# A change to a kernel

A Trainium2 kernel in raw Bass for eight cores. Each change is traced through the code before it is run; then its result is given, and at the end why.

## The inputs

From the reference program:

~~~python
D_MODEL = 1024
BATCH = 16
SEQ = 2048
DEPTH = 2
DEC_BATCH = 128
DEC_SEQ = 8
PAST_LEN = 16384
PAGE_SIZE = 128
N_HEADS = 8
N_KV_HEADS = 2
HEAD_DIM = 64
GQA_GROUP = N_HEADS // N_KV_HEADS
ATTN_WIDTH = N_HEADS * HEAD_DIM
KV_WIDTH = N_KV_HEADS * HEAD_DIM
POOL_WINDOWS = (2, 4, 8, 16)
POOL_WIDTH = D_MODEL - ATTN_WIDTH
POOL_GROUP = POOL_WIDTH // len(POOL_WINDOWS)
POOL_HIST = max(POOL_WINDOWS) - 1
MIX_WIDTH = ATTN_WIDTH + POOL_WIDTH
IN_WIDTH = ATTN_WIDTH + 2 * KV_WIDTH + POOL_WIDTH
WINDOW = 128
BLOCK = WINDOW
ROT_DIM = HEAD_DIM // 4
ROPE_THETA = 500000.0
D_FF = 4 * D_MODEL
N_META = 16
RMS_EPS = 1e-5
kernel_name = "hymba_pool_swa_sink_hybrid_step"
def setup_inputs(seed: int = 0) -> dict:
    key = jax.random.key(seed)
    ks = jax.random.split(key, 17)
    n = lambda k, s, sc=1.0: jax.random.normal(k, s, jnp.float32) * sc
    return {
        "x_prompt": n(ks[0], (BATCH, SEQ, D_MODEL)),
        "x_sample": n(ks[1], (DEC_BATCH, DEC_SEQ, D_MODEL)),
        "cache_k": n(ks[2], (DEPTH, DEC_BATCH, WINDOW, N_KV_HEADS, HEAD_DIM)),
        "cache_v": n(ks[3], (DEPTH, DEC_BATCH, WINDOW, N_KV_HEADS, HEAD_DIM)),
        "state_pool": n(ks[4], (DEPTH, DEC_BATCH, POOL_HIST, POOL_WIDTH)),
        "meta_tokens": n(ks[5], (N_META, D_MODEL)),
        "ln1": 1.0 + n(ks[6], (DEPTH, D_MODEL), 0.02),
        "w_in": n(ks[7], (DEPTH, D_MODEL, IN_WIDTH), D_MODEL ** -0.5),
        "attn_sinks": n(ks[8], (DEPTH, N_HEADS), 0.5),
        "pool_w": n(ks[9], (DEPTH, len(POOL_WINDOWS), POOL_GROUP, POOL_GROUP), POOL_GROUP ** -0.5),
        "pool_scale": 1.0 + n(ks[10], (DEPTH, POOL_WIDTH), 0.1),
        "w_out": n(ks[11], (DEPTH, MIX_WIDTH, D_MODEL), MIX_WIDTH ** -0.5),
        "ln2": 1.0 + n(ks[12], (DEPTH, D_MODEL), 0.02),
        "w_up": n(ks[13], (DEPTH, D_MODEL, D_FF), D_MODEL ** -0.5),
        "w_down": n(ks[14], (DEPTH, D_FF, D_MODEL), D_FF ** -0.5),
        "ln_f": 1.0 + n(ks[15], (D_MODEL,), 0.02),
    }
~~~

## The kernel

This version passes the check below. Parts that the changes do not touch are left out, as marked.

~~~python
import contextlib
import numpy as np
import ml_dtypes
import concourse.bass as bass
import concourse.mybir as mybir
from concourse.bass_utils import run_bass_kernel_spmd
F32 = mybir.dt.float32
BF16 = mybir.dt.bfloat16
AF = mybir.ActivationFunctionType
ALU = mybir.AluOpType
AX = mybir.AxisListType
D = 1024
L = 2
NCORES = 8
SEQ = 2048
PAST = 16384
NEG = -30000.0
SCALE = 0.125
EPS = 1e-5
WINS = (2, 4, 8, 16)
NTOK = 16 + 2 * SEQ + 128
NH = 3
WR = 4
NP = 16
GROUPS = [
# ... lines 26 to 29 left out
AHEAD = 4.0
START = """
# ... lines 32 to 39 left out
UPB, DNB, ATB = (0, 1), (2, 3), (4, 5, 6, 7)
def _bf(a):
    return np.asarray(a, dtype=np.float32).astype(ml_dtypes.bfloat16)
# ... lines 43 to 84 left out
    def __init__(self, bank, k):
        self.bank, self.k = bank, k
class Tile:
    def __init__(self, n, g, kind, seq, r, col, kb):
        self.n, self.g, self.kind, self.seq, self.r, self.col, self.kb = n, g, kind, seq, r, col, kb
        self.l = g.l
        self.kv_only = kind == "M" and g.l == 1
        self.rope = 0 if kind == "M" else 17 if kind == "S" else 1 + r
        self.mask = 2 if kind == "M" else 1 if r == 0 else 0
        self.out = kind == "S" or (kind == "P" and r == 15)
        self.par = n % 2
        self.ring = 5 if kind == "M" else 6 if kind == "S" else None
        self.width = 16 if kind == "M" else 128
class Run:
    def __init__(self, seq, col, n, off, hist, tok, last):
        self.seq, self.col, self.n, self.off, self.hist, self.tok, self.last = seq, col, n, off, hist, tok, last
class Group:
    def __init__(self, i, l, m):
        self.i, self.l, self.m = i, l, m
        self.tiles, self.runs, self.blocks = [], [], []
        self.sample = None
        self.n = 0
        self.c0 = 16 if l == 1 and m == 0 else 0
        self.slot = i % NH
class Plan:
    def __init__(self):
        self.groups, self.tiles = [], []
# ... lines 112 to 119 left out
        self.use, self.end, self.steps = {}, {}, []
# ... lines 121 to 126 left out
    def add_group(self, l, m):
# ... lines 128 to 131 left out
        for s in GROUPS[l][m]:
            if s == "M":
                self.tile(g, "M", None, None, 0, 0)
                meta = True
                g.n = 16
            elif s == "S":
                g.sample = self.tile(g, "S", None, None, g.n, None)
                g.runs.append(Run("S", g.n, 128, None, None, 16 + 2 * SEQ, True))
                g.n += 128
            else:
# ... lines 142 to 144 left out
                for r in range(r0, r0 + k):
                    self.tile(g, "P", seq, r, g.n, blk + 1 + r - r0)
# ... lines 147 to 152 left out
    def tile(self, g, kind, seq, r, col, kb):
        t = Tile(len(self.tiles), g, kind, seq, r, col, kb)
        if kind == "P":
            t.ring = sum(1 for o in self.tiles if o.kind == "P") % 5
        t.left = next((o for o in self.tiles if o.l == t.l and o.kind == "P" and (o.seq, o.r) == (seq, (r or 0) - 1)), None)
        if kind == "P" and r == 0:
            t.left = next(o for o in self.tiles if o.l == t.l and o.kind == "M")
        self.tiles.append(t)
        g.tiles.append(t)
        return t
# ... lines 163 to 191 left out
    BANKS = {"rs": 1, "u": 1, "qkv": 2, "tr": 1, "trs": 2, "sc": 2, "pt": 1, "pv": 1, "op": 1, "fd": 2, "kc": 1, "ss": 1, "st": 1, "sv": 1, "sa": 1, "mc": 2, "mt": 1, "mv": 1}
    HELD = {"rs": "nx", "sc": "ex", "ss": "se", "mc": "mx"}
    def needs(self, st):
# ... lines 195 to 244 left out
        def after(o, s):
            if o is None:
                return []
            if o.kv_only:
                return [("tr", o)] if s[0] != "qkv" else [("qkv", o)]
            if o.kind == "S" and s[0] not in ("qkv",):
                return [("trs", o)] if s[0] == "tr" else [("sa", o, 3)]
            if o.kind == "M" and s[0] in ("sc", "ex", "nm", "pt", "pv"):
                return [({"sc": "mc", "ex": "mx", "nm": "mn", "pt": "mt", "pv": "mv"}[s[0]], o)]
            return [(s[0], o) + s[1:]]
# ... lines 255 to 291 left out
        T = st[2]
# ... lines 293 to 312 left out
        last = 0
# ... lines 314 to 349 left out
    def bank(self, b):
        self.nuse[b] += 1
        return Use(b, self.nuse[b] - 1)
    def choose(self, k, own=False):
        n = self.BANKS.get(k, 0)
        idle = [b for b in self.idle if b in ATB or own]
# ... lines 356 to 365 left out
    def first(self, st):
        return st[0] not in ("up", "dn") and (self.owner(st) == 0 or st == ("rs", self.groups[1], 1)) and ("up", 0) not in self.end
    def alone(self, st):
        return (st[1], st[2]) in ((self.groups[0], 1), (self.groups[-1], 3))
# ... lines 370 to 391 left out
        elif k in self.BANKS and st not in self.use:
# ... lines 393 to 423 left out
    def ready(self, st):
        when = self.could(st)
        return when is not None and when <= max(self.clock[self.cost(st)[0][0]], self.clock["pe"]) + 0.1
    def fill(self, slot):
        more = True
        while more:
# ... lines 430 to 442 left out
    def named(self, word):
        k, *at = word.split(".")
        at = [int(x) for x in at]
        if k in ("sq", "rs", "nx", "u", "w", "ws", "me", "ms", "op"):
            return (k, self.groups[at[0]], *at[1:])
        return (k, *at) if k in ("fd", "ps") else (k, self.tiles[at[0]], *at[1:])
    def start(self):
        for word in START.split():
            st = self.named(word)
            self.todo.remove(next(x for x in self.todo if x[2] == st))
            assert self.could(st) is not None, word
            self.put(st)
# ... lines 455 to 470 left out
    def owner(self, st):
        if st[0] == "ps":
            return 0
        if st[0] == "fd":
            return 0 if st[1] == 0 else len(GROUPS[0])
        return st[1].i if st[0] in ("sq", "rs", "nx", "u", "w", "ws", "me", "ms", "op") else st[1].g.i
# ... lines 477 to 509 left out
    def end_up(self, u):
        self.put(("up", u))
    def end_dn(self, s):
        self.put(("dn", s))
# ... lines 514 to 598 left out
def cast_in(i, q):
    return i <= stored_in(q)
def stored_in(q):
    return 1 + q % 2
def build_program():
    nc = bass.Bass("TRN2", target_bir_lowering=False)
    dt_in = lambda n, s, d=F32: nc.dram_tensor(n, list(s), d, kind="ExternalInput").ap()
    dt_out = lambda n, s: nc.dram_tensor(n, list(s), F32, kind="ExternalOutput").ap()
    dt_tmp = lambda n, s, d: nc.dram_tensor(n, list(s), d, kind="Internal").ap()
# ... lines 608 to 638 left out
    STEPS, groups, use = plan.steps, plan.groups, plan.use
    first_group = {0: groups[0], 1: groups[len(GROUPS[0])]}
    alone_norms = [(groups[0], 1), (groups[-1], 3)]
    stack = contextlib.ExitStack()
    def sb(name, shape, dt=F32):
        return stack.enter_context(nc.sbuf_tensor("s_" + name, list(shape), dt))
    def sbn(name, n, shape, dt=F32):
        return [sb("%s%d" % (name, i), shape, dt) for i in range(n)]
    def sem(name):
        return stack.enter_context(nc.semaphore(name))
    h_t = sbn("h", NH, [128, 8, 512])
# ... lines 650 to 659 left out
    onef_t = sb("onef", [128, 128])
    masks_t = sb("masks", [128, 6, 256], BF16)
    rope_t = sb("rope", [128, 18, 32])
    gain_t = sb("gain", [128, 5, 8])
# ... lines 664 to 670 left out
    sq_t = sbn("sq", 2, [128, 512])
    acc_t = sb("acc", [128, 512])
# ... lines 673 to 698 left out
    ps_all = stack.enter_context(nc.psum_tensor("ps_all", [128, 8, 512], F32))
    ps_t = [ps_all[:, i, :] for i in range(8)]
# ... lines 701 to 704 left out
    def P_of(t):
        return P_other if t.g.i == 0 and t.n % 2 else P_t[:]
    def qk_of(t):
        return qk_other if t.g.i == 0 and t.n % 2 else qk_t[:]
    qS_t = P_t[0:64, 4:8, :].rearrange("p h s -> p (h s)")
    kcT_t = PT_t[0:64, 4:8, :, :].rearrange("p h f t -> p (h f t)").rearrange("p (j k t) -> p j k t", j=4, k=2)
    FULL = [sem("full%d" % b) for b in range(8)]
    FREE = [sem("free%d" % b) for b in range(8)]
    D_H = [sem("d_h%d" % i) for i in range(NH)]
    D_H0 = [sem("d_h_first%d" % i) for i in range(4)]
    D_WUP = [sem("d_wup%d" % i) for i in range(WR)]
    D_WDN = [sem("d_wdn%d" % i) for i in range(WR)]
    C_WUP = [sem("c_wup%d" % i) for i in range(WR)]
    C_WDN = [sem("c_wdn%d" % i) for i in range(WR)]
    D_SUP = [sem("d_upstore%d" % i) for i in range(WR)]
    D_SDN = [sem("d_dnstore%d" % i) for i in range(WR)]
    D_CVT = [sem("d_cvt%d" % i) for i in range(2)]
    D_WIN = [[sem("d_win%d_%d" % (l, i)) for i in range(3)] for l in range(L)]
    D_WOUT = [sem("d_wout%d" % l) for l in range(L)]
    D_PW, D_ID, D_ONES, D_MASK, D_SMASK = sem("d_pw"), sem("d_ident"), sem("d_ones"), sem("d_masks"), sem("d_smasks")
    D_ROPE, D_PSC, D_SINK, D_GAIN, D_RC, D_SINKC = sem("d_rope"), sem("d_pscale"), sem("d_sinkb"), sem("d_gain"), sem("d_rcount"), sem("d_sinkc")
    D_KC = [sem("d_kc%d" % i) for i in range(2)]
    D_VC = [sem("d_vc%d" % i) for i in range(2)]
    D_HIST, D_NPS, D_NPP, D_KVF, D_OUT = sem("d_hist"), sem("d_nps"), sem("d_npp"), sem("d_kvf"), sem("d_out")
    A_SQ, A_LN, A_R, A_RL = sem("a_square"), sem("a_ln"), sem("a_rstd"), sem("a_relu")
    A_QK, A_SNK, A_SSNK, A_KVF = sem("a_qk_copied"), sem("a_sink_exp"), sem("a_s_sink_exp"), sem("a_kvf")
    V_X, V_RT, V_D, V_TM, V_KF, V_KP = sem("v_normed"), sem("v_ropet"), sem("v_pooled"), sem("v_meta_mean"), sem("v_kf"), sem("v_key_left")
    V_KM, V_KB, A_KT = sem("v_meta_keys"), sem("v_key_block"), sem("a_keys")
    V_MAX, V_NEG, V_SNK, V_DEN, V_RCP, V_P = sem("v_max"), sem("v_neg"), sem("v_sink"), sem("v_den"), sem("v_rcp"), sem("v_P")
    V_SMAX, V_SNEG, V_SSNK, V_SDEN, V_SRCP = sem("v_s_max"), sem("v_s_neg"), sem("v_s_sink"), sem("v_s_den"), sem("v_s_rcp")
    V_MSK, V_SMSK, V_SM = sem("v_mask"), sem("v_s_mask"), sem("v_s_m")
    V_NSINK, V_MMAX, V_MNEG, V_MSHIFT, V_MSUM = sem("v_neg_sink"), sem("v_meta_max"), sem("v_meta_neg"), sem("v_meta_shifted"), sem("v_meta_sum")
    V_MDEN, V_MRCP, V_MP, A_MSNK = sem("v_meta_den"), sem("v_meta_rcp"), sem("v_meta_P"), sem("a_meta_sink_exp")
    V_INIT, V_PW, V_ONES, E_SQ = sem("v_init"), sem("v_pw"), sem("v_ones"), sem("pe_summed")
    P_SUM, P_LO, P_C, P_W, P_INIT = sem("p_sum"), sem("p_lo"), sem("p_chain"), sem("p_window"), sem("p_init")
    def cvt_done(e, i):
        e.wait_ge(D_CVT[i % 2], 16 * (i // 2 + 1))
    def landed_up(p):
        return (C_WUP if cast_in(p // NP, p % NP) else D_WUP)[p % WR]
    def landed_dn(p):
        return (C_WDN if cast_in(p // NP, p % NP) else D_WDN)[p % WR]
    converts = [(win_d[:, k:k + 2], w_in[1, :, k:k + 2]) for k in range(0, 8, 2)]
    converts += [(wout_d[:, k:k + 2], w_out[1, :, k:k + 2]) for k in range(0, 8, 2)]
    for p_ in range(NP):
        converts.append((up_d[1, p_], w_up[1, p_]))
        converts.append((dn_d[1, p_], w_dn[1, p_]))
    def pooled_norms(g, w):
        return sum(1 for o in plan.norms[:g.norm[w]] if o not in alone_norms)
    def s_index(t, T):
        return 4 * t.l + T
    def norm_x(g):
        return x_t[g.i % 2]
    def x_done(e, g, w, k):
        if k < 7:
            e.wait_ge(V_X, 7 * g.norm[w] + k + 1)
        else:
            u = use["rs", g, w][0]
            e.wait_ge(FREE[u.bank], u.k + 1)
# ... lines 763 to 768 left out
    def ordinal(*st):
        return nth[st]
    def pe_program(pe):
        def claim(u):
            if u.k:
                pe.wait_ge(FREE[u.bank], u.k)
        def free(u):
            pe.wait_ge(FREE[u.bank], u.k + 1)
        def up(U):
# ... lines 778 to 783 left out
            for k in range(8):
                if U % 32 == 0:
                    x_done(pe, g, 2, k)
                r = pe.matmul(ps_t[u.bank][:, 0:g.n - g.c0], lhsT=wup_t[p % WR][:, k, (i % 2) * 128:(i % 2) * 128 + 128],
                              rhs=x[:, k, g.c0:g.n], start=(k == 0), stop=(k == 7))
            r.then_inc(FULL[u.bank], 1)
        def dn(S):
            g, c, p = groups[S // 32], S % 8, S // 2
            u = use["dn", S][0]
            if S % 2 == 0:
                pe.wait_ge(landed_dn(p), plan.dma["wd", p])
            if c == 0:
                for i in (6, 7):
                    free(use["up", S + i][0])
            claim(u)
            for fc in range(8):
                r = pe.matmul(ps_t[u.bank][:, 0:g.n - g.c0], lhsT=wdn_t[p % WR][:, fc, (c % 2) * 128:(c % 2) * 128 + 128],
                              rhs=aT_t[S // 8 % 2][:, fc, 0:g.n - g.c0], start=(fc == 0), stop=(fc == 7))
            r.then_inc(FULL[u.bank], 1)
        def sums(g, w, c):
            u, m = use["rs", g, w][0], g.norm[w]
            if c == 0:
                claim(u)
                pe.wait_ge(V_ONES, 1)
            pe.wait_ge(A_SQ, 8 * m + c + 1)
            r = pe.matmul(ps_t[u.bank][:, 0:g.n], lhsT=onef_t[:], rhs=sq_t[c % 2][:, 0:g.n], start=(c == 0), stop=(c == 7))
            r.then_inc(E_SQ if c < 7 else FULL[u.bank], 1)
        def rs(g, w):
            u = use["rs", g, w][0]
            pe.wait_ge(P_LO, pooled_norms(g, w) + 1)
            if pooled_norms(g, w) == 0:
                pe.wait_ge(D_ONES, 16)
            claim(u)
            pe.matmul(ps_t[u.bank][:, 0:g.n], lhsT=ones_t[:], rhs=hi_t[:, 0:g.n], start=True, stop=False)
            pe.matmul(ps_t[u.bank][:, 0:g.n], lhsT=ones_t[:], rhs=lo_t[:, 0:g.n], start=False, stop=True).then_inc(FULL[u.bank], 1)
        def uproj(g, f):
            u = use["u", g, f][0]
            if g.m == 0 and f == 0:
                pe.wait_ge(D_WIN[g.l][2], 16)
            x_done(pe, g, 1, 7)
            claim(u)
            for k in range(8):
                r = pe.matmul(ps_t[u.bank][:, 0:g.n], lhsT=win_t[:, k, 768 + f * 128:896 + f * 128], rhs=norm_x(g)[:, k, 0:g.n], start=(k == 0), stop=(k == 7))
            r.then_inc(FULL[u.bank], 1)
        def qkv(t):
            g = t.g
            for u, c0, c1 in ((use["qkv", t][0], 0, 512), (use["qkv", t][1], 512, 768)):
                claim(u)
                for k in range(8):
                    if t is g.tiles[0] and c0 == 0:
                        x_done(pe, g, 1, k)
                        if g.m == 0 and k % 4 == 0:
                            pe.wait_ge(D_WIN[g.l][k // 4], 16)
                    r = pe.matmul(ps_t[u.bank][:, 0:c1 - c0], lhsT=norm_x(g)[:, k, t.col:t.col + 128], rhs=win_t[:, k, c0:c1], start=(k == 0), stop=(k == 7))
                r.then_inc(FULL[u.bank], 1)
        def tr(t):
            u = use["tr", t][0]
            if t is plan.tiles[0]:
                pe.wait_ge(D_ID, 16)
            free(use["qkv", t][1])
            claim(u)
            out = ps_t[u.bank].bitcast(BF16)
            for c in range(5):
                r = pe.transpose(out=out[:, c * 128:(c + 1) * 128], in_=qk_of(t)[:, c * 128:(c + 1) * 128], identity=ident_t[:])
            r.then_inc(FULL[u.bank], 1)
        def trs(t):
            ua, ub = use["trs", t]
            free(use["qkv", t][1])
            claim(ua)
            out = ps_t[ua.bank].bitcast(BF16)
            for hh in range(8):
                r = pe.transpose(out=out[0:64, hh * 128:(hh + 1) * 128], in_=qk_t[:, hh * 64:(hh + 1) * 64], identity=ident_t[:])
            r.then_inc(FULL[ua.bank], 1)
            claim(ub)
            out = ps_t[ub.bank].bitcast(BF16)
            pe.transpose(out=out[0:64, 0:128], in_=qk_t[:, 512:576], identity=ident_t[:])
            pe.transpose(out=out[0:64, 128:256], in_=qk_t[:, 576:640], identity=ident_t[:]).then_inc(FULL[ub.bank], 1)
# ... lines 861 to 880 left out
        def ptr(t, h):
            u = use["pt", t, h][0]
            pe.wait_ge(V_P, ordinal("nm", t, h) + 1)
            claim(u)
            out = ps_t[u.bank].bitcast(BF16)
            for h4 in range(4):
                for hf in range(2):
                    c = (h4 * 2 + hf) * 128
                    r = pe.transpose(out=out[:, c:c + 128], in_=P_of(t)[:, h * 4 + h4, hf * 128:(hf + 1) * 128], identity=ident_t[:])
            r.then_inc(FULL[u.bank], 1)
# ... lines 891 to 904 left out
        def meta_ptr(t):
            u = use["mt", t][0]
            pe.wait_ge(V_MP, 1)
            claim(u)
            out = ps_t[u.bank].bitcast(BF16)
            for hh in range(8):
                r = pe.transpose(out=out[0:16, hh * 128:(hh + 1) * 128], in_=P_meta[:, hh, :], identity=ident_t[:])
            r.then_inc(FULL[u.bank], 1)
        def meta_pv(t):
            u = use["mv", t][0]
            free(use["mt", t][0])
            claim(u)
            for kv in range(2):
                r = pe.matmul(ps_t[u.bank][kv * 64:(kv + 1) * 64, 0:64].rearrange("p (c t) -> p c t", c=4), lhsT=v_t[t.ring][0:16, kv * 64:(kv + 1) * 64],
                              rhs=PT_meta[0:16].rearrange("p (c k) t -> p k c t", k=2)[:, kv], start=True, stop=True, tile_position=(0, kv * 64))
            r.then_inc(FULL[u.bank], 1)
        def values(t):
            return v_t[t.left.ring], v_t[t.ring]
        def pv(t):
            u = use["pv", t][0]
            for h in range(2):
                free(use["pt", t, h][0])
            claim(u)
            for hf, v in enumerate(values(t)):
                for kv in range(2):
                    r = pe.matmul(ps_t[u.bank][kv * 64:(kv + 1) * 64, :].rearrange("p (c t) -> p c t", c=4), lhsT=v[:, kv * 64:(kv + 1) * 64],
                                  rhs=PT_t[:].rearrange("p (c k) f t -> p k f c t", k=2)[:, kv, hf], start=(hf == 0), stop=(hf == 1),
                                  tile_position=(0, kv * 64))
            r.then_inc(FULL[u.bank], 1)
# ... lines 934 to 953 left out
        def fold(l, f):
            if f == 0:
                pe.wait_ge(D_WOUT[l], 16)
                pe.wait_ge(V_PW, 4 * (l + 1))
            for hf, u in enumerate(use["fd", l, f]):
                claim(u)
                pe.matmul(ps_t[u.bank], lhsT=pw_t[:, f, :], rhs=wout_t[:, 4 + f, hf * 512:(hf + 1) * 512], start=True, stop=True).then_inc(FULL[u.bank], 1)
        def kc(t, T):
            u = use["kc", t, T][0]
            pe.wait_ge(D_KC[T % 2], 16 * (s_index(t, T) // 2 + 1))
            claim(u)
            out = ps_t[u.bank].bitcast(BF16)
            for j_ in range(4):
                for kv in range(2):
                    c = (j_ * 2 + kv) * 128
                    r = pe.transpose(out=out[0:64, c:c + 128], in_=kc_t[T % 2][:, j_, kv * 64:(kv + 1) * 64], identity=ident_t[:])
            r.then_inc(FULL[u.bank], 1)
# ... lines 971 to 985 left out
        def st(t, T):
            u = use["st", t, T][0]
            free(use["ss", t, T][0])
            claim(u)
            out = ps_t[u.bank].bitcast(BF16)
            for kv in range(2):
                for hf in range(2):
                    c = (kv * 2 + hf) * 128
                    r = pe.transpose(out=out[:, c:c + 128], in_=P_t[:, (T % 2) * 2 + kv, hf * 128:(hf + 1) * 128], identity=ident_t[:])
            r.then_inc(FULL[u.bank], 1)
# ... lines 996 to 1009 left out
        def sa(t, T):
            u = use["sa", t, T][0]
            free(use["sv", t, T][0])
            claim(u)
            pe.transpose(out=ps_t[u.bank].bitcast(BF16)[:, 0:128], in_=a_t[:, (T % 2) * 128:(T % 2) * 128 + 128], identity=ident_t[:]).then_inc(FULL[u.bank], 1)
# ... lines 1015 to 1058 left out
    def act_program(act):
        def copy(out, in_):
            return act.activation(out=out, in_=in_, func=AF.Copy)
        def filled(u):
            act.wait_ge(FULL[u.bank], u.k + 1)
        def freed(u):
            act.wait_ge(FREE[u.bank], u.k + 1)
        def square(g, w, c):
            m = g.norm[w]
            if w == 1 and g.i == 0 and c % 2 == 0:
                act.wait_ge(D_H0[c // 2], 32 * len(g.runs))
            elif w == 1 and c == 0:
                act.wait_ge(D_H[g.slot], g.h_in)
            elif w == 2:
                freed(use["op", g, c][0])
            elif w == 3:
                freed(use["dn", 32 * g.i + 24 + c][0])
            q = pooled_norms(g, w)
            if (g, w) in alone_norms:
                d = alone_norms.index((g, w))
                if c >= 2:
                    act.wait_ge(E_SQ, 7 * d + c - 1)
                elif m:
                    act.wait_ge(P_SUM, 7 * q)
            elif c >= 2:
                act.wait_ge(P_SUM, 7 * q + max(1, c - 2))
            elif q:
                act.wait_ge(P_SUM, 7 * q - 1 + c)
            act.activation(out=sq_t[c % 2][:, 0:g.n], in_=h_t[g.slot][:, c, 0:g.n], func=AF.Square).then_inc(A_SQ, 1)
        def rstd(g, w):
            u, m = use["rs", g, w][0], g.norm[w]
            filled(u)
            r = ps_t[u.bank][:, 0:g.n]
            act.activation(out=r, in_=r, func=AF.Ln, bias=eps_t[:, 0:1], scale=1.0 / D).then_inc(A_LN, 1)
            act.wait_ge(A_LN, m + 1)
            act.activation(out=r, in_=r, func=AF.Exp, scale=-0.5).then_inc(A_R, 1)
        def uproj(g, f):
            u = use["u", g, f][0]
            filled(u)
            o = ("w", g, f - 1) if f else ("w", groups[g.i - 1], 3) if g.i else None
            if o:
                act.wait_ge(V_D, plan.nw[o] + 1)
            else:
                act.wait_ge(P_INIT, 2)
            for run in g.runs:
                src = ps_t[u.bank][:, run.col:run.col + run.n]
                if run.seq == "S":
                    if g.l == 1 and f == 0:
                        act.wait_ge(D_NPS, 16)
                    r = copy(us_t[:, f, 240:368].rearrange("p (i s) -> p s i", s=16), src.rearrange("p (s i) -> p s i", s=16))
                else:
                    r = copy(ux_t[:, run.off + 16:run.off + 16 + run.n], src)
            r.then_inc(FREE[u.bank], 1)
        def qkv(t):
            u0, u1 = use["qkv", t]
            filled(u0)
            copy(qk_of(t)[:, 0:512], ps_t[u0.bank])
            filled(u1)
            copy(qk_of(t)[:, 512:640], ps_t[u1.bank][:, 0:128])
            if t.out:
                if t.o > 1:
                    act.wait_ge(D_KVF, t.kvf_before)
                copy(kvf_t[:], ps_t[u1.bank][:, 0:256]).then_inc(A_KVF, 1)
            copy(v_t[t.ring][:], ps_t[u1.bank][:, 128:256]).then_inc(A_QK, 1)
        def tr(t):
            if t.kv_only:
                return
            u = use["tr", t][0]
            if t.kind == "M":
                act.wait_ge(V_KM, 1)
            else:
                if copied[t.n]:
                    act.wait_ge(V_KB, sum(copied[:t.n + 1]))
                filled(u)
                copy(kT_t[:, t.kb, :], ps_t[u.bank].bitcast(BF16)[:, 512:640]).then_inc(A_KT, 1)
            copy(qT_t[t.par][:].rearrange("p c t -> p (c t)"), ps_t[u.bank].bitcast(BF16)[:, 0:512]).then_inc(FREE[u.bank], 1)
        def exps(t, h):
            sT = st_t[t.par]
# ... lines 1137 to 1143 left out
            for c2 in range(2):
                for kv, u in enumerate(use["sc", t, h]):
# ... lines 1146 to 1148 left out
                    if c2 == 1:
                        r.then_inc(FREE[u.bank], 1)
            act.activation(out=sT[:, 40 + h * 4:44 + h * 4], in_=sT[:, 32 + h * 4:36 + h * 4], func=AF.Exp).then_inc(A_SNK, 1)
        def pT(t):
            u = use["pt", t, 0][0]
            filled(u)
            copy(PT_t[:, 0:4, :, :].rearrange("p h f t -> p (h f t)"), ps_t[u.bank].bitcast(BF16)).then_inc(FREE[u.bank], 1)
        def pv(t):
            u = use["pv", t][0]
            filled(u)
            copy(mix_t[:, 0:4, t.col:t.col + 128], ps_t[u.bank].rearrange("p (c t) -> p c t", c=4)).then_inc(FREE[u.bank], 1)
        def meta_exps(t):
            sT = st_t[t.par]
            act.wait_ge(V_MSHIFT, 2)
            for kv, u in enumerate(use["mc", t]):
                act.activation(out=P_meta.rearrange("p (c k) s -> p k c s", k=2)[:, kv], in_=ps_t[u.bank][:, 0:64].rearrange("p (c k) -> p c k", c=4),
                               func=AF.Exp).then_inc(FREE[u.bank], 1)
            act.activation(out=sT[:, 40:48], in_=sT[:, 32:40], func=AF.Exp).then_inc(A_MSNK, 1)
        def meta_pT(t):
            u = use["mt", t][0]
            filled(u)
            copy(PT_meta[0:16], ps_t[u.bank].bitcast(BF16)[0:16, :].rearrange("p (h t) -> p h t", h=8)[:, :, 0:16]).then_inc(FREE[u.bank], 1)
        def meta_pv(t):
            u = use["mv", t][0]
            filled(u)
            copy(mix_t[:, 0:4, 0:16], ps_t[u.bank][:, 0:64].rearrange("p (c t) -> p c t", c=4)).then_inc(FREE[u.bank], 1)
        def up(U):
            g, i = groups[U // 32], U % 8
            u = use["up", U][0]
            filled(u)
            x = ps_t[u.bank][:, 0:g.n - g.c0]
            act.activation(out=x, in_=x, func=AF.Relu).then_inc(A_RL, 1)
            if i == 0 and U >= 16:
                filled(use["dn", U - 9][0])
            act.wait_ge(A_RL, U + 1)
            act.activation(out=aT_t[U // 8 % 2][:, i, 0:g.n - g.c0], in_=x, func=AF.Square).then_inc(FREE[u.bank], 1)
        def fold(l, f):
            u = use["fd", l, f][0]
            filled(u)
            copy(wout_t[:, 4 + f, 0:512], ps_t[u.bank]).then_inc(FREE[u.bank], 1)
            if l == 0:
                u = use["fd", l, f][1]
                filled(u)
                copy(wout_t[:, 4 + f, 512:1024], ps_t[u.bank]).then_inc(FREE[u.bank], 1)
        def kc(t, T):
            u = use["kc", t, T][0]
            filled(u)
            copy(kcT_t.rearrange("p j k t -> p (j k t)"), ps_t[u.bank].bitcast(BF16)[0:64, :]).then_inc(FREE[u.bank], 1)
        def se(t, T):
            c = s_index(t, T)
            u = use["ss", t, T][0]
            sT = sts_t[T % 2]
            act.wait_ge(V_SSNK, c + 1)
            for kv in range(2):
                r = act.activation(out=P_t[:, (T % 2) * 2 + kv, :], in_=ps_t[u.bank][:, kv * 256:kv * 256 + 256], func=AF.Exp,
                                   bias=sT[:, 4 + kv:5 + kv], scale=SCALE, accum_out=sT[:, 6 + kv:7 + kv])
            r.then_inc(FREE[u.bank], 1)
            act.activation(out=sT[:, 10:12], in_=sT[:, 8:10], func=AF.Exp).then_inc(A_SSNK, 1)
        def st(t, T):
            u = use["st", t, T][0]
            filled(u)
            copy(PT_t[:, (T % 2) * 2:(T % 2) * 2 + 2, :, :].rearrange("p h f t -> p (h f t)"), ps_t[u.bank].bitcast(BF16)[:, 0:512]).then_inc(FREE[u.bank], 1)
        def sa(t, T):
            u = use["sa", t, T][0]
            filled(u)
            dst = mix_t[:, 0:4, t.col + 32 * T:t.col + 32 * T + 32]
            copy(dst.rearrange("p h (j i) -> p h j i", j=4),
                 ps_t[u.bank].bitcast(BF16)[:, 0:128].rearrange("p (j h i) -> p h j i", j=4, h=4)).then_inc(FREE[u.bank], 1)
        act.dma_start(out=ones_t[:], in_=ones_d).then_inc(D_ONES, 16)
        act.dma_start(out=ident_t[:], in_=ident_d).then_inc(D_ID, 16)
        act.dma_start(out=gain_t[:], in_=gain_d).then_inc(D_GAIN, 16)
        act.wait_ge(V_INIT, 1)
        act.activation(out=warm_t[:], in_=eps_t[:], func=AF.Square)
# ... lines 1222 to 1253 left out
            elif k == "st":
                st(s[1], s[2])
            elif k == "sa":
                sa(s[1], s[2])
    def dve_program(dve):
        early_scores = 2 * sum(1 for t in plan.tiles if t.g.i == 0 and t.kind == "P")
        def filled(u):
            dve.wait_ge(FULL[u.bank], u.k + 1)
        def times(out, in_, scalar):
            return dve.tensor_scalar(out=out, in0=in_, scalar1=scalar, scalar2=None, op0=ALU.mult)
        def normed(g, w, c):
            u, m = use["rs", g, w][0], g.norm[w]
            if c == 0:
                dve.wait_ge(A_R, m + 1)
                if m == 0:
                    dve.wait_ge(D_GAIN, 16)
                if w == 1 and g.i >= 2:
                    filled(use["up", 32 * (g.i - 1) - 1][0])
                if w == 2:
                    for b in [use["qkv", t][1] for t in g.tiles] + [use["u", g, f][0] for f in range(4)]:
                        filled(b)
            h = h_t[g.slot][:, c, 0:g.n]
            out = h if w == 3 else norm_x(g)[:, c, 0:g.n]
            i = 4 if w == 3 else 2 * g.l + w - 1
            r = dve.scalar_tensor_tensor(out=out, in0=h, scalar=gain_t[:, i, c:c + 1], in1=ps_t[u.bank][:, 0:g.n], op0=ALU.mult, op1=ALU.mult)
            if c < 7:
                r.then_inc(V_X, 1)
            else:
                r.then_inc(FREE[u.bank], 1)
        def mean(g, f):
            sums = (pa_t, pb_t)[f % 2]
            dve.wait_ge(P_W, plan.nw["w", g, f] + 1)
            if f == 0 and g.i:
                filled(use["op", groups[g.i - 1], 7][0])
            runs = [run for run in g.runs if run.seq != "S"]
            for run in runs:
                o, n, c = run.off + 16, run.n, run.col
                if run.hist == "zero" and g.l == 0:
                    if f == 0:
                        dve.wait_ge(D_RC, 16)
                    dve.tensor_tensor(out=tm_t[:], in0=sums[:, o:o + 16], in1=rc_t[:, f, :], op=ALU.mult).then_inc(V_TM, 1)
                    dve.wait_ge(V_TM, f + 1)
                    dve.tensor_tensor(out=mix_t[:, 4 + f, c:c + 16], in0=tm_t[:], in1=ux_t[:, o:o + 16], op=ALU.subtract)
# ... lines 1297 to 1300 left out
        def mean_s(g, f):
            sums = (pa_t, pb_t)[f % 2]
            dve.wait_ge(P_W, plan.nw["ws", g, f] + 1)
            c = g.sample.col
            dve.scalar_tensor_tensor(out=mix_t[:, 4 + f, c:c + 128].rearrange("p (s i) -> p i s", s=16),
                                     in0=sums[:, 240:368].rearrange("p (i s) -> p i s", s=16), scalar=1.0 / WINS[f],
                                     in1=us_t[:, f, 240:368].rearrange("p (i s) -> p i s", s=16), op0=ALU.mult, op1=ALU.subtract).then_inc(V_D, 1)
        def rope(t):
            u0, u1 = use["qkv", t]
# ... lines 1310 to 1321 left out
            dve.tensor_tensor(out=tA[:], in0=x3[:, :, 0:16], in1=cc, op=ALU.mult)
            dve.tensor_tensor(out=tB[:, :, 0:8], in0=x3[:, :, 8:16], in1=ns, op=ALU.mult).then_inc(V_RT, 1)
            dve.tensor_tensor(out=tB[:, :, 8:16], in0=x3[:, :, 0:8], in1=psn, op=ALU.mult).then_inc(FREE[u0.bank], 1)
            dve.wait_ge(FREE[u0.bank], u0.k + 1)
            dve.tensor_tensor(out=qk_of(t).rearrange("p (h d) -> p h d", h=10)[:, :, 0:16], in0=tA[:], in1=tB[:], op=ALU.add).then_inc(FREE[u1.bank], 1)
# ... lines 1327 to 1351 left out
        def keys_s(t):
            ua, ub = use["trs", t]
            filled(ua)
            src = ps_t[ua.bank].bitcast(BF16)
            for kv in range(2):
                r = dve.tensor_copy(out=qS_t[:, kv * 512:(kv + 1) * 512].rearrange("p (s h i) -> p h s i", s=16, h=4),
                                    in_=src[0:64, :].rearrange("p (h g s i) -> p g h s i", h=4, g=2, s=16)[:, kv])
            r.then_inc(FREE[ua.bank], 1)
            filled(ub)
            dve.tensor_copy(out=kS_t[:].rearrange("p h t -> p (h t)"), in_=ps_t[ub.bank].bitcast(BF16)[0:64, 0:256]).then_inc(FREE[ub.bank], 1)
        def scores(t, h):
# ... lines 1363 to 1379 left out
            dve.wait_ge(V_MAX, 2 * n + 2)
            dve.scalar_tensor_tensor(out=sT[:, 16 + c0:20 + c0], in0=sT[:, c0:c0 + 4], scalar=-SCALE, in1=negsink, op0=ALU.mult, op1=ALU.min).then_inc(V_NEG, 1)
            dve.wait_ge(V_NEG, n + 1)
            dve.tensor_tensor(out=sT[:, 32 + c0:36 + c0], in0=sink, in1=sT[:, 16 + c0:20 + c0], op=ALU.add).then_inc(V_SNK, 1)
        def meta_scores(t):
# ... lines 1385 to 1387 left out
            dve.wait_ge(D_SINK, 16)
            dve.tensor_scalar(out=sinkn_t[:], in0=sinkb_t[:], scalar1=-1.0, scalar2=None, op0=ALU.mult).then_inc(V_NSINK, 1)
            for kv, u in enumerate(us):
                filled(u)
# ... lines 1392 to 1394 left out
            dve.wait_ge(V_NSINK, 1)
            dve.scalar_tensor_tensor(out=sT[:, 16:24], in0=sT[:, 0:8], scalar=-SCALE, in1=negsink, op0=ALU.mult, op1=ALU.min).then_inc(V_MNEG, 1)
            dve.wait_ge(V_MNEG, 1)
            dve.tensor_tensor(out=sT[:, 32:40], in0=sink, in1=sT[:, 16:24], op=ALU.add)
            for kv, u in enumerate(us):
                x = ps_t[u.bank][:, 0:64].rearrange("p (c k) -> p c k", c=4)
                shift = sT[:, 16:24].rearrange("p (c k) -> p k c", k=2)[:, kv].unsqueeze(2).to_broadcast([128, 4, 16])
                dve.scalar_tensor_tensor(out=x, in0=x, scalar=SCALE, in1=shift, op0=ALU.mult, op1=ALU.add).then_inc(V_MSHIFT, 1)
        def meta_normalise(t):
            sT = st_t[t.par]
            dve.wait_ge(A_MSNK, 1)
            for u in use["mc", t]:
                dve.wait_ge(FREE[u.bank], u.k + 1)
            dve.tensor_reduce(out=sT[:, 24:32], in_=P_meta, axis=AX.X, op=ALU.add).then_inc(V_MSUM, 1)
            dve.wait_ge(V_MSUM, 1)
            dve.tensor_tensor(out=sT[:, 48:56], in0=sT[:, 40:48], in1=sT[:, 24:32], op=ALU.add).then_inc(V_MDEN, 1)
            dve.wait_ge(V_MDEN, 1)
            dve.reciprocal(out=sT[:, 56:64], in_=sT[:, 48:56]).then_inc(V_MRCP, 1)
            dve.wait_ge(V_MRCP, 1)
            dve.tensor_tensor(out=P_meta, in0=P_meta, in1=sT[:, 56:64].unsqueeze(2).to_broadcast([128, 8, 16]), op=ALU.mult).then_inc(V_MP, 1)
        def normalise(t, h):
            n = ordinal("nm", t, h)
            sT = st_t[t.par]
            c0 = 4 * h
            dve.wait_ge(A_SNK, ordinal("ex", t, h) + 1)
            dve.tensor_tensor(out=sT[:, 48 + c0:52 + c0], in0=sT[:, 40 + c0:44 + c0], in1=sT[:, 24 + c0:28 + c0], op=ALU.add).then_inc(V_DEN, 1)
            dve.wait_ge(V_DEN, n + 1)
            dve.reciprocal(out=sT[:, 56 + c0:60 + c0], in_=sT[:, 48 + c0:52 + c0]).then_inc(V_RCP, 1)
            dve.wait_ge(V_RCP, n + 1)
            for hh in range(c0, c0 + 4):
                r = times(P_of(t)[:, hh, :], P_of(t)[:, hh, :], sT[:, 56 + hh:57 + hh])
            r.then_inc(V_P, 1)
        def pT(t):
            u = use["pt", t, 1][0]
            filled(u)
            dve.tensor_copy(out=PT_t[:, 4:8, :, :].rearrange("p h f t -> p (h f t)"), in_=ps_t[u.bank].bitcast(BF16)).then_inc(FREE[u.bank], 1)
        def add_h(g, c, u):
            h = h_t[g.slot][:, c, g.c0:g.n]
            filled(u)
            dve.tensor_tensor(out=h, in0=h, in1=ps_t[u.bank][:, 0:g.n - g.c0], op=ALU.add).then_inc(FREE[u.bank], 1)
        def scale_pool(l):
            dve.wait_ge(D_PW, 16 * (l + 1))
            if l == 0:
                dve.wait_ge(D_PSC, 16)
            for i in range(4):
                times(pw_t[:, i, :], pw_t[:, i, :], pscale_t[:, l * 4 + i:l * 4 + i + 1]).then_inc(V_PW, 1)
        def fold(l, f):
            if l == 0:
                return
            u = use["fd", l, f][1]
            filled(u)
            dve.tensor_copy(out=wout_t[:, 4 + f, 512:1024], in_=ps_t[u.bank]).then_inc(FREE[u.bank], 1)
        def ss(t, T):
# ... lines 1448 to 1459 left out
            dve.wait_ge(V_SMAX, c + 1)
            dve.scalar_tensor_tensor(out=sT[:, 2:4], in0=sT[:, 0:2], scalar=SCALE, in1=sc, op0=ALU.mult, op1=ALU.max).then_inc(V_SM, 1)
            dve.wait_ge(V_SM, c + 1)
            dve.tensor_scalar(out=sT[:, 4:6], in0=sT[:, 2:4], scalar1=-1.0, scalar2=None, op0=ALU.mult).then_inc(V_SNEG, 1)
            dve.wait_ge(V_SNEG, c + 1)
            dve.tensor_tensor(out=sT[:, 8:10], in0=sc, in1=sT[:, 4:6], op=ALU.add).then_inc(V_SSNK, 1)
        def st(t, T):
            c = s_index(t, T)
            sT = sts_t[T % 2]
            dve.wait_ge(A_SSNK, c + 1)
            dve.tensor_tensor(out=sT[:, 12:14], in0=sT[:, 10:12], in1=sT[:, 6:8], op=ALU.add).then_inc(V_SDEN, 1)
            dve.wait_ge(V_SDEN, c + 1)
            dve.reciprocal(out=sT[:, 14:16], in_=sT[:, 12:14]).then_inc(V_SRCP, 1)
        def sv(t, T):
            u = use["sv", t, T][0]
            filled(u)
            dve.wait_ge(V_SRCP, s_index(t, T) + 1)
            dve.tensor_tensor(out=a_t[:, (T % 2) * 128:(T % 2) * 128 + 128].rearrange("p (k d) -> p k d", k=2),
                              in0=ps_t[u.bank][:, 0:128].rearrange("p (k d) -> p k d", k=2),
                              in1=sts_t[T % 2][:, 14:16].unsqueeze(2).to_broadcast([128, 2, 64]), op=ALU.mult).then_inc(FREE[u.bank], 1)
        dve.memset(eps_t[:], EPS).then_inc(V_INIT, 1)
        dve.memset(onef_t[:], 1.0).then_inc(V_ONES, 1)
        dve.wait_ge(V_INIT, 1)
        for s in STEPS:
# ... lines 1484 to 1522 left out
    def pool_program(pool):
        chain = [0]
        def link(op):
            op.then_inc(P_C, 1)
            chain[0] += 1
        def linked():
            pool.wait_ge(P_C, chain[0])
        def add(out, a, b):
            return pool.tensor_tensor(out=out, in0=a, in1=b, op=ALU.add)
        windows = [0]
        first_sample = next(t for t in plan.tiles if t.kind == "S")
        def pooled():
            if windows[0]:
                pool.wait_ge(V_D, windows[0])
        def squares(g, w, c):
            m = g.norm[w]
            q = pooled_norms(g, w)
            if c == 0 or (g, w) in alone_norms:
                return
            pool.wait_ge(A_SQ, 8 * m + c + 1)
            acc = acc_t[:, 0:g.n]
            if c == 1:
                add(acc, sq_t[0][:, 0:g.n], sq_t[1][:, 0:g.n]).then_inc(P_SUM, 1)
            else:
                pool.wait_ge(P_SUM, 7 * q + c - 1)
                add(acc, acc, sq_t[c % 2][:, 0:g.n]).then_inc(P_SUM, 1)
            if c == 7:
                if q:
                    u = use[("rs",) + plan.norms[m - 1]][0]
                    pool.wait_ge(FULL[u.bank], u.k + 1)
                pool.wait_ge(P_SUM, 7 * q + 7)
                link(pool.tensor_copy(out=hi_t[:, 0:g.n], in_=acc))
                linked()
                pool.tensor_tensor(out=lo_t[:, 0:g.n], in0=acc, in1=hi_t[:, 0:g.n], op=ALU.subtract).then_inc(P_LO, 1)
        def double(u, n, f, unit, first, done):
            src = u
            lo = first
            for i in range(f + 1):
                step = unit << i
                lo += step
                dst = (pa_t, pb_t)[i % 2]
                linked()
                op = add(dst[:, lo:n], src[:, lo:n], src[:, lo - step:n - step])
                if i == f:
                    op.then_inc(done, 1)
                else:
                    link(op)
                src = dst
        def window(g, f):
            u = use["u", g, f][0]
            pool.wait_ge(FREE[u.bank], u.k + 1)
            pooled()
            ux = ux_t
            runs = [run for run in g.runs if run.seq != "S"]
            for run in runs:
                src = {"zero": uz_t[:, 1:16], "prev": uh_t[:, f, 1:16], "meta": um_t[:, f, 1:16]}[run.hist]
                link(pool.tensor_copy(out=ux[:, run.off + 1:run.off + 16], in_=src))
                linked()
            for run in runs:
                end = run.off + 16 + run.n
                tail = ux[:, end - 15:end]
                if run.last:
                    if g.l and f == 0:
                        pool.wait_ge(D_NPP, 32)
                    pool.tensor_copy(out=un_t[run.seq][:, f, :], in_=tail)
                else:
                    link(pool.tensor_copy(out=uh_t[:, f, 1:16], in_=tail))
                if run.hist == "zero":
                    link(pool.tensor_copy(out=um_t[:, f, 1:16], in_=ux[:, run.off + 17:run.off + 32]))
            double(ux, runs[-1].off + 16 + runs[-1].n, f, 1, 1, P_W)
            windows[0] += 1
        def window_s(g, f):
            if f == 0:
                pool.wait_ge(D_HIST, 16 * (g.l + 1))
            pooled()
            double(us_t[:, f, :], 368, f, 16, 0, P_W)
            windows[0] += 1
        def load_up(p):
            if p >= WR:
                u = use["up", 2 * (p - WR) + 1][0]
                pool.wait_ge(FULL[u.bank], u.k + 1)
                if ("su", p - WR) in plan.dma:
                    pool.wait_ge(D_SUP[p % WR], plan.dma["su", p - WR])
            pool.dma_start(out=wup_t[p % WR][:].rearrange("p k n -> p (k n)"), in_=w_up[0, p % NP]).then_inc(landed_up(p), 16)
        def load_dn(p):
            if p >= WR:
                u = use["dn", 2 * (p - WR) + 1][0]
                pool.wait_ge(FULL[u.bank], u.k + 1)
                if ("sd", p - WR) in plan.dma:
                    pool.wait_ge(D_SDN[p % WR], plan.dma["sd", p - WR])
            pool.dma_start(out=wdn_t[p % WR][:].rearrange("p k n -> p (k n)"), in_=w_dn[0, p % NP]).then_inc(landed_dn(p), 16)
# ... lines 1614 to 1619 left out
        pool.dma_start(out=win_t[:, :, 768:1280], in_=w_in[0, :, :, 768:1280]).then_inc(D_WIN[0][2], 16)
        pool.wait_ge(P_INIT, 2)
        pool.wait_ge(D_H[groups[1].slot], groups[1].h_in)
        pool.dma_start(out=pw_t[:], in_=pool_w[0]).then_inc(D_PW, 16)
        pool.dma_start(out=wout_t[:], in_=w_out[0]).then_inc(D_WOUT[0], 16)
        for p in range(WR):
            load_up(p)
            load_dn(p)
        for s in STEPS:
            k = s[0]
            if k == "sq":
                squares(s[1], s[2], s[3])
            elif k == "w":
                window(s[1], s[2])
            elif k == "ws":
                window_s(s[1], s[2])
            elif k == "wu" and cast_in(s[1] // NP, s[1] % NP):
                load_up(s[1])
            elif k == "wd" and cast_in(s[1] // NP, s[1] % NP):
                load_dn(s[1])
            elif k == "cvt":
                if s[1] == 0:
                    u = use["fd", 0, 3][1]
                    pool.wait_ge(FULL[u.bank], u.k + 1)
                    pool.dma_start(out=pw_t[:], in_=pool_w[1]).then_inc(D_PW, 16)
# ... lines 1645 to 1657 left out
    def sp_program(sp):
        def load(g, c):
# ... lines 1660 to 1664 left out
            if c == 0:
                for run in g.runs:
                    if g.l == 1:
                        for o in groups[:len(GROUPS[0])]:
                            if any(r.tok < run.tok + run.n and run.tok < r.tok + r.n for r in o.runs):
                                sp.wait_ge(D_H[o.slot], o.h_out)
                if g.h_free:
                    sp.wait_ge(D_H[g.slot], g.h_free)
            src = hm_d if g.l else xT_d
            for run in g.runs:
                sp.dma_start(out=h_t[g.slot][:, c, run.col:run.col + run.n], in_=src[:, c, run.tok:run.tok + run.n]).then_inc(D_H[g.slot] if g.i else D_H0[c // 2], 16)
        def keep(g, c):
            u = use["dn", 32 * g.i + 24 + c][0]
            sp.wait_ge(FREE[u.bank], u.k + 1)
            for run in g.runs:
                sp.dma_start(out=hm_d[:, c, run.tok:run.tok + run.n], in_=h_t[g.slot][:, c, run.col:run.col + run.n]).then_inc(D_H[g.slot], 16)
        def out(g, c):
            x_done(sp, g, 3, c)
            for run in g.runs:
                a = max(run.col, g.c0)
                b, tok = run.col + run.n, run.tok + a - run.col
                sp.dma_start(out=yT_d[:, c - 1:c + 1, tok:tok + b - a], in_=h_t[g.slot][:, c - 1:c + 1, a:b]).then_inc(D_H[g.slot], 16)
        def new_rows(t):
            sp.wait_ge(V_KF, t.o)
            sp.dma_start(out=nkv[t.l, 2 if t.kind == "S" else t.seq], in_=kvf_t[:]).then_inc(D_KVF, 16)
        def load_up(p):
            i, q = p // NP, p % NP
            u = use["up", 2 * (p - WR) + 1][0]
            sp.wait_ge(FULL[u.bank], u.k + 1)
            if ("su", p - WR) in plan.dma:
# ... lines 1695 to 1717 left out
        sp.dma_start(out=rope_t[:], in_=rope_d).then_inc(D_ROPE, 16)
        sp.dma_start(out=masks_t[:, 0:3], in_=masks_d[:, 0:3]).then_inc(D_MASK, 16)
        sp.dma_start(out=sinkb_t[:], in_=sinkb).then_inc(D_SINK, 16)
        sp.dma_start(out=pscale_t[:], in_=pscale).then_inc(D_PSC, 16)
        sp.dma_start(out=rc_t[:], in_=rcount_d).then_inc(D_RC, 16)
        sp.dma_start(out=sinkc_t[:], in_=sinkc).then_inc(D_SINKC, 16)
# ... lines 1724 to 1800 left out
_CACHE = {}
def kernel(x_prompt, x_sample, cache_k, cache_v, state_pool, meta_tokens, ln1, w_in, attn_sinks,
# ... lines 1803 to 1838 left out
    R = res.results
# ... lines 1840 to 1851 left out
~~~

## The check

Each version is built for the chip and then run in the instruction-level simulator with its race detector on. The run must end, and the outputs must be finite and agree with the reference within bounds. A version can fail by a data race, a semaphore race, a deadlock, NaN or inf, wrong values, a read of memory that it has not written, or a refusal by the build. The simulator fills memory that was never written with NaN and refuses most reads of bytes that still belong to an earlier tile. The race detector takes semaphore waits and drains, with what follows from them, as order. Queue order serves between TensorE's matmuls and transposes, except in the row-tile case below; on another engine it does not order a compute instruction's write after an earlier compute instruction's read, whatever the distance. It also counts as data races, when nothing orders them, two engines on one PSUM bank and 32-partition quadrant, reads included; two matmuls from different row tiles of one tiling mode into one bank and quadrant; and two Pool instructions in which different Q7 cores both read or both write the same 16 partitions, the cores being counted from each operand's start partition. A wait on an engine's compute instruction covers its earlier compute instructions. Most reads of SBUF or PSUM bytes last written under another tensor's name are refused, padding included.

## Change 1, to the kernel above

~~~diff
--- before.py
+++ after.py
@@ -727,6 +727,7 @@
     D_VC = [sem("d_vc%d" % i) for i in range(2)]
     D_HIST, D_NPS, D_NPP, D_KVF, D_OUT = sem("d_hist"), sem("d_nps"), sem("d_npp"), sem("d_kvf"), sem("d_out")
     A_SQ, A_LN, A_R, A_RL = sem("a_square"), sem("a_ln"), sem("a_rstd"), sem("a_relu")
+    A_HG, P_LAST = sem("a_gained"), sem("p_last")
     A_QK, A_SNK, A_SSNK, A_KVF = sem("a_qk_copied"), sem("a_sink_exp"), sem("a_s_sink_exp"), sem("a_kvf")
     V_X, V_RT, V_D, V_TM, V_KF, V_KP = sem("v_normed"), sem("v_ropet"), sem("v_pooled"), sem("v_meta_mean"), sem("v_kf"), sem("v_key_left")
     V_KM, V_KB, A_KT = sem("v_meta_keys"), sem("v_key_block"), sem("a_keys")
@@ -802,6 +803,17 @@
             r.then_inc(FULL[u.bank], 1)
         def sums(g, w, c):
             u, m = use["rs", g, w][0], g.norm[w]
+            if w == 3:
+                if c == 7:
+                    claim(u)
+                    out = ps_t[u.bank][:, 0:g.n]
+                    pe.wait_ge(A_SQ, 8 * m + 7)
+                    pe.matmul(out, lhsT=onef_t[:], rhs=sq_t[0][:, 0:g.n], start=True, stop=False)
+                    pe.wait_ge(P_SUM, 7 * pooled_norms(g, w) + 5)
+                    pe.matmul(out, lhsT=onef_t[:], rhs=acc_t[:, 0:g.n], start=False, stop=False)
+                    pe.wait_ge(A_SQ, 8 * m + 8)
+                    pe.matmul(out, lhsT=onef_t[:], rhs=sq_t[1][:, 0:g.n], start=False, stop=True).then_inc(FULL[u.bank], 1)
+                return
             if c == 0:
                 claim(u)
                 pe.wait_ge(V_ONES, 1)
@@ -1074,24 +1086,24 @@
             elif w == 3:
                 freed(use["dn", 32 * g.i + 24 + c][0])
             q = pooled_norms(g, w)
-            if (g, w) in alone_norms:
-                d = alone_norms.index((g, w))
+            if m == 0:
                 if c >= 2:
-                    act.wait_ge(E_SQ, 7 * d + c - 1)
-                elif m:
-                    act.wait_ge(P_SUM, 7 * q)
+                    act.wait_ge(E_SQ, c - 1)
             elif c >= 2:
                 act.wait_ge(P_SUM, 7 * q + max(1, c - 2))
             elif q:
                 act.wait_ge(P_SUM, 7 * q - 1 + c)
             act.activation(out=sq_t[c % 2][:, 0:g.n], in_=h_t[g.slot][:, c, 0:g.n], func=AF.Square).then_inc(A_SQ, 1)
+            if g is groups[-1] and w == 3 and c >= 6:
+                act.wait_ge(A_SQ, 8 * m + c + 1)
+                act.activation(out=h_t[g.slot][:, c, 0:g.n], in_=h_t[g.slot][:, c, 0:g.n], func=AF.Copy, scale=gain_t[:, 4, c:c + 1]).then_inc(A_HG, 1)
         def rstd(g, w):
             u, m = use["rs", g, w][0], g.norm[w]
             filled(u)
             r = ps_t[u.bank][:, 0:g.n]
             act.activation(out=r, in_=r, func=AF.Ln, bias=eps_t[:, 0:1], scale=1.0 / D).then_inc(A_LN, 1)
             act.wait_ge(A_LN, m + 1)
-            act.activation(out=r, in_=r, func=AF.Exp, scale=-0.5).then_inc(A_R, 1)
+            act.activation(out=sq_t[0][:, 0:g.n] if g is groups[-1] and w == 3 else r, in_=r, func=AF.Exp, scale=-0.5).then_inc(A_R, 1)
         def uproj(g, f):
             u = use["u", g, f][0]
             filled(u)
@@ -1263,6 +1275,8 @@
             return dve.tensor_scalar(out=out, in0=in_, scalar1=scalar, scalar2=None, op0=ALU.mult)
         def normed(g, w, c):
             u, m = use["rs", g, w][0], g.norm[w]
+            if g is groups[-1] and w == 3 and c >= 6:
+                return
             if c == 0:
                 dve.wait_ge(A_R, m + 1)
                 if m == 0:
@@ -1275,7 +1289,8 @@
             h = h_t[g.slot][:, c, 0:g.n]
             out = h if w == 3 else norm_x(g)[:, c, 0:g.n]
             i = 4 if w == 3 else 2 * g.l + w - 1
-            r = dve.scalar_tensor_tensor(out=out, in0=h, scalar=gain_t[:, i, c:c + 1], in1=ps_t[u.bank][:, 0:g.n], op0=ALU.mult, op1=ALU.mult)
+            r = dve.scalar_tensor_tensor(out=out, in0=h, scalar=gain_t[:, i, c:c + 1], in1=sq_t[0][:, 0:g.n] if g is groups[-1] and w == 3 else ps_t[u.bank][:, 0:g.n],
+                                         op0=ALU.mult, op1=ALU.mult)
             if c < 7:
                 r.then_inc(V_X, 1)
             else:
@@ -1537,7 +1552,8 @@
         def squares(g, w, c):
             m = g.norm[w]
             q = pooled_norms(g, w)
-            if c == 0 or (g, w) in alone_norms:
+            last = g is groups[-1] and w == 3
+            if c == 0 or m == 0 or last and c > 5:
                 return
             pool.wait_ge(A_SQ, 8 * m + c + 1)
             acc = acc_t[:, 0:g.n]
@@ -1554,6 +1570,11 @@
                 link(pool.tensor_copy(out=hi_t[:, 0:g.n], in_=acc))
                 linked()
                 pool.tensor_tensor(out=lo_t[:, 0:g.n], in0=acc, in1=hi_t[:, 0:g.n], op=ALU.subtract).then_inc(P_LO, 1)
+        def last_normed(g, c):
+            pool.wait_ge(A_R, g.norm[3] + 1)
+            pool.wait_ge(A_HG, 2)
+            h = h_t[g.slot][:, c, 0:g.n]
+            pool.tensor_tensor(out=h, in0=h, in1=sq_t[0][:, 0:g.n], op=ALU.mult).then_inc(P_LAST, 1)
         def double(u, n, f, unit, first, done):
             src = u
             lo = first
@@ -1629,6 +1650,8 @@
             k = s[0]
             if k == "sq":
                 squares(s[1], s[2], s[3])
+            elif k == "nx" and s[1] is groups[-1] and s[2] == 3 and s[3] >= 6:
+                last_normed(s[1], s[3])
             elif k == "w":
                 window(s[1], s[2])
             elif k == "ws":
@@ -1679,7 +1702,10 @@
             for run in g.runs:
                 sp.dma_start(out=hm_d[:, c, run.tok:run.tok + run.n], in_=h_t[g.slot][:, c, run.col:run.col + run.n]).then_inc(D_H[g.slot], 16)
         def out(g, c):
-            x_done(sp, g, 3, c)
+            if g is groups[-1] and c == 7:
+                sp.wait_ge(P_LAST, 2)
+            else:
+                x_done(sp, g, 3, c)
             for run in g.runs:
                 a = max(run.col, g.c0)
                 b, tok = run.col + run.n, run.tok + a - run.col
~~~

### Trace

**Step 1. The hunks.**
- Semaphores: adds `A_HG` and `P_LAST`.
- PE `sums`: for `w == 3` there is one body at `c == 7`. It does three matmuls over `sq_t[0]`, `acc_t` and `sq_t[1]` into the rs bank, and no longer increments `E_SQ`.
- ACT `square`: the alone branch now applies only for `m == 0`. For the last norm at c of 6 and 7, an in-place Copy of `h_t` scaled by `gain_t[:, 4, c]` increments `A_HG`.
- ACT `rstd`: the last norm's Exp goes to `sq_t[0]` in SBUF.
- DVE `normed`: c of 6 and 7 are skipped for the last norm, and in1 becomes `sq_t[0]`.
- Pool `squares`: the last norm now adds c = 1..5. The new `last_normed` multiplies chunks 6 and 7 and increments `P_LAST`, from a new dispatch on `nx`.
- SP `out`: the last group at c = 7 waits `P_LAST` 2.

**Step 2. Counts entering the last norm.** Let M be its norm index. `alone_norms` still holds two entries, so `pooled_norms` excludes the first norm and q = M − 1. This takes groups[0], w = 1 as norm 0. The Pool line `use[("rs",) + plan.norms[m - 1]]` under `if q` needs that to name the preceding pooled norm. Each pooled norm adds 7 to `P_SUM`, so it stands at 7q on entry.

**Step 3. Can ACT overwrite `sq_t` too early?** The waits by trip are:
- c = 0: 7q − 1. The previous norm's sixth add, c = 6, was the last reader of buffer 0.
- c = 1: 7q, its seventh add, the last reader of buffer 1.
- c = 2 and c = 3: 7q + 1. The first add reads both buffers.
- c = 4: 7q + 2, the c = 2 add.
- c = 5: 7q + 3, the c = 3 add.
- c = 6: 7q + 4, the c = 4 add.
- c = 7: 7q + 5, the c = 5 add.

Pool returns for c > 5, so exactly five increments exist and 7q + 5 is the highest value asked for. No wait exceeds the supply.

**Step 4. Is the accumulator safe and complete?** Pool at c = 1 waits `A_SQ` 8M + 2 and writes `acc_t`. The previous pooled norm read `acc_t` in `hi_t` and `lo_t`. Queue order on Pool does not settle a write after a read, so another link is needed. `P_LO` follows the lo subtraction, PE `rs` waits for it before `FULL`, and ACT `rstd` waits `FULL` before its own later squares. The last group's w = 3 squares also follow its down projection, which needs the earlier norms. The `A_SQ` wait therefore carries the order. Trips c = 2..5 wait 7q + c − 1, the preceding add. At the end `acc_t` holds chunks 0 through 5.

**Step 5. The three matmuls.** `A_SQ` 8M + 7 means chunk 6 is in `sq_t[0]`. `P_SUM` 7q + 5 means the accumulator is finished, and `A_SQ` 8M + 8 means chunk 7 is in `sq_t[1]`. The total is 6 + 1 + 1 = 8 chunks, each counted once. The start flags are True, False, False on one region, which the Trainium skill's PSUM page gives as the form of an accumulation group. All operands are fp32, the output is at most 512 columns, and `onef_t` was covered by the norm-0 wait on `V_ONES`.

Does the removed `E_SQ` leave a waiter? The only remaining wait is `c - 1` for `m == 0`, up to 6, and norm 0 emits seven. The later claim of the bank still precedes its first write.

**Step 6. Does PE block on something behind it?** The old c = 7 trip also waited `A_SQ` 8M + 8, which needs the last `dn` to be freed. The new c = 7 trip waits for the same event plus `P_SUM` 7q + 5. That needs Pool trips c ≤ 5, which depend only on ACT squares. ACT's added self-wait on `A_SQ` concerns an instruction already issued. No cycle appears. The PE dispatch is left out. The w = 3 body fits per-chunk calls for the alone norm, as the old `sums` required.

**Step 7. The in-place gain on ACT.** The Square of `h_t[..., c]` is a read, and the Copy then writes the same bytes. The line `act.wait_ge(A_SQ, 8 * m + c + 1)` orders them. The write follows `freed(use["dn", 32 * g.i + 24 + c][0])`, hence DVE's final add and its earlier norm reads. A scale read from a `[128,1]` SBUF operand is allowed according to the Trainium skill's ScalarE page. Its tables page notes that id 128 (Copy) gets special operand handling without giving a restriction on scale. `gain_t` has landed for ACT through DVE, which waits `D_GAIN` at norm 0 and is later waited on by ACT. Chunks 6 and 7 become h·gain exactly once.

**Step 8. Can Exp into `sq_t[0]` collide?** Its last readers are the first PE matmul and the Pool add c = 4. ACT waits the rs bank's `FULL`, issued after all three matmuls, and already waited for `P_SUM`. The earlier ACT write of chunk 6 is covered too, since PE waited on it. `A_LN` orders Ln before Exp. The Exp reads PSUM and writes fp32 into SBUF at up to 512 columns, which fits the tile.

**Step 9. DVE consumers.** DVE at c = 0 waits `A_R` M + 1, then reads h, the gain and `sq_t[0]`. All start at partition 0, so the quadrant hazard in the Trainium skill's VectorE page is absent. Trips 0..5 raise `V_X` to 7M + 6. SP at c = 1, 3, 5 asks for 7M + 2, 7M + 4 and 7M + 6, and each is met. The c = 7 `FREE` increment is gone. The printed waiter for it was `x_done(..., 7)`, now replaced. The last norm's bank has no printed later claim, and the tail of the PE, DVE, Pool and SP programs is left out.

**Step 10. Pool consumers.** `last_normed` waits `A_R` M + 1, which publishes `sq_t[0]`, and `A_HG` 2, which publishes both scaled chunks. All three operands are SBUF, which matters because Pool has no PSUM access. That explains moving rstd there. Both instructions use the same start partition, so each core keeps its own 16 partitions. They write chunks 6 and 7, while DVE writes 0 through 5, so the outputs are disjoint. Shared reads of `sq_t[0]` between two engines are harmless in SBUF. The dispatch needs `nx` steps to carry a fourth field, which `normed(g, w, c)` suggests though its caller is left out.

**Step 11. Output.** SP waits `P_LAST` 2. Only Pool increments it, twice, so both chunks are written before the DMA of `c - 1:c + 1` = 6:8. ACT's writes precede these through `A_HG`. The value is h·gain·rstd in every chunk, in a different multiplication order only.

**Step 12. Forecast.** No fault was followed to failure. The riskiest new access is the Exp write to `sq_t[0]`, which reuses a buffer read by PE and Pool. `filled(u)` in `rstd`, behind PE's `P_SUM` wait, closes it. The remaining doubt lies in left-out dispatch, tail waits and the builder's treatment of Copy with a pointer scale. The forecast is that the version passes.

Verdict before the run: it passes the check (chance of passing: 87 in 100).

### Result

The version passed the check.

## Why change 1 passed

A near version failed with a data race:

~~~text
PsumBankConflict: PSUM bank conflict (core 0): DVE READ(ps_all) and the earlier Activation READ(ps_all) both use PSUM bank 4, partitions 0-31, and nothing orders them: the earlier instruction is Activation instruction #2869 and engine DVE is only synchronized with Activation instructions through #2868.
Prior Instruction I-24217 : ACT Activation out=[dt.float32@s_sq0_set:[[512, 128], [1, 384]]] in=[dt.float32@ps_all_set+2048:[[4096, 128], [1, 384]], 0, 1, 0] func=ActivationFunctionType.Copy  update:S[a_rstd_copied]++1
[cut]
~~~

From that version to this one:

~~~diff
--- before.py
+++ after.py
@@ -728,5 +728,5 @@
     D_HIST, D_NPS, D_NPP, D_KVF, D_OUT = sem("d_hist"), sem("d_nps"), sem("d_npp"), sem("d_kvf"), sem("d_out")
     A_SQ, A_LN, A_R, A_RL = sem("a_square"), sem("a_ln"), sem("a_rstd"), sem("a_relu")
-    A_RS, A_HG, P_LAST = sem("a_rstd_copied"), sem("a_gained"), sem("p_last")
+    A_HG, P_LAST = sem("a_gained"), sem("p_last")
     A_QK, A_SNK, A_SSNK, A_KVF = sem("a_qk_copied"), sem("a_sink_exp"), sem("a_s_sink_exp"), sem("a_kvf")
     V_X, V_RT, V_D, V_TM, V_KF, V_KP = sem("v_normed"), sem("v_ropet"), sem("v_pooled"), sem("v_meta_mean"), sem("v_kf"), sem("v_key_left")
@@ -1104,8 +1104,5 @@
             act.activation(out=r, in_=r, func=AF.Ln, bias=eps_t[:, 0:1], scale=1.0 / D).then_inc(A_LN, 1)
             act.wait_ge(A_LN, m + 1)
-            act.activation(out=r, in_=r, func=AF.Exp, scale=-0.5).then_inc(A_R, 1)
-            if g is groups[-1] and w == 3:
-                act.wait_ge(A_R, m + 1)
-                copy(sq_t[0][:, 0:g.n], r).then_inc(A_RS, 1)
+            act.activation(out=sq_t[0][:, 0:g.n] if g is groups[-1] and w == 3 else r, in_=r, func=AF.Exp, scale=-0.5).then_inc(A_R, 1)
         def uproj(g, f):
             u = use["u", g, f][0]
@@ -1293,5 +1290,6 @@
             out = h if w == 3 else norm_x(g)[:, c, 0:g.n]
             i = 4 if w == 3 else 2 * g.l + w - 1
-            r = dve.scalar_tensor_tensor(out=out, in0=h, scalar=gain_t[:, i, c:c + 1], in1=ps_t[u.bank][:, 0:g.n], op0=ALU.mult, op1=ALU.mult)
+            r = dve.scalar_tensor_tensor(out=out, in0=h, scalar=gain_t[:, i, c:c + 1], in1=sq_t[0][:, 0:g.n] if g is groups[-1] and w == 3 else ps_t[u.bank][:, 0:g.n],
+                                         op0=ALU.mult, op1=ALU.mult)
             if c < 7:
                 r.then_inc(V_X, 1)
@@ -1574,5 +1572,5 @@
                 pool.tensor_tensor(out=lo_t[:, 0:g.n], in0=acc, in1=hi_t[:, 0:g.n], op=ALU.subtract).then_inc(P_LO, 1)
         def last_normed(g, c):
-            pool.wait_ge(A_RS, 1)
+            pool.wait_ge(A_R, g.norm[3] + 1)
             pool.wait_ge(A_HG, 2)
             h = h_t[g.slot][:, c, 0:g.n]
~~~

The risky spot is rstd for the last norm, which both DVE and Pool must read. Pool cannot touch PSUM, so the value has to be in SBUF. Here the Exp itself reads PSUM and writes `sq_t[0]`, then raises `A_R`. That Exp is the last printed access to the rs bank in this norm: DVE's `in1` is `sq_t[0]` too, and `last_normed` waits `A_R`. `filled(u)`, behind PE's matmuls and its `P_SUM` wait, protects the old contents of `sq_t[0]`.

The near version wrote Exp back to `r`, raised `A_R`, then ran `copy(sq_t[0][:, 0:g.n], r)` with `A_RS`. DVE waited only for `A_R` and read the same bank through `in1=ps_t[u.bank]`. The message names the ACT Copy, `S[a_rstd_copied]++1`, on bank 4, with DVE synchronized through #2868 and the Copy being #2869. So #2868 is likely the Exp. The deciding rule is in the message, the stated check and the Trainium skill's PSUM page: two engines on one bank and quadrant must be ordered, reads against reads included. For other norms DVE still reads PSUM after `A_R`, safely, because no ACT read follows the Exp. The near version was not run on a chip.

The trace in hindsight. The forecast was right. Step 8 decided it, with steps 9 and 10: one Exp reads PSUM, and both consumers take SBUF after `A_R`. The trace never asked whether ACT and DVE could meet in the rs bank, which is the risk that the near version exposes.

Step 6 is false in "which depend only on ACT squares": for c = 2 to 5 Pool also waits `P_SUM` 7q + 1 to 7q + 4, its own preceding adds. No cycle follows from that.

Step 11 is false in "in a different multiplication order only": DVE computes (h·gain)·rstd through `op0` and `op1`, and ACT's scaled Copy followed by Pool's multiply forms the product in the same order. The verdict does not depend on it.

Steps 6, 9 and 10 rested on left-out dispatch or tail lines. The pass settles, for the build and the simulator, the doubts about dispatch, the tail and Copy with a pointer scale.

To carry over. When a PSUM result gains a second reader on another engine, check that the two readers are ordered on that bank and quadrant, reads included, rather than only each behind the write of the value.
